# A change to a kernel

A Trainium2 kernel in raw Bass. Each change is traced through the code before it is run; then its result is given, and at the end why.

## The inputs

From the reference program:

~~~python
D_MODEL = 1024
BATCH = 1
SEQ = 512
DEPTH = 2
CTX_LEN = 256
GRID_W = 64
N_EVEN = (DEPTH + 1) // 2
N_ODD = DEPTH // 2
N_MOD = 9
D_FF = 2816
NORM_EPS = 1e-6
NEG_INF = -1e30
ROPE_BASE = 10000.0
NA_HEADS = 8
NA_HD = 64
NA_WIN_H = 8
NA_WIN_W = 16
NA_QB_W = 16
NA_KB_W = NA_QB_W + NA_WIN_W
NA_PROJ = 3 * NA_HEADS * NA_HD
DN_HEADS = 4
DN_DK = 128
DN_DV = 128
DN_CONV = 5
DN_CHUNK = 64
DN_QKV = DN_HEADS * (2 * DN_DK + DN_DV)
DN_PROJ = DN_QKV + DN_HEADS * DN_DV + 4 * DN_HEADS
EVEN_PROJ = NA_PROJ + DN_PROJ
EVEN_MIX_W = NA_HEADS * NA_HD + DN_HEADS * DN_DV
SWA_HEADS = 16
SWA_KV_HEADS = 4
SWA_HD = 64
SWA_WINDOW = 128
SWA_BLOCK = 128
ODD_PROJ = (SWA_HEADS + 2 * SWA_KV_HEADS) * SWA_HD
ODD_MIX_W = SWA_HEADS * SWA_HD
kernel_name = "hybrid_na_deltanet_swa_prefix_dit"
_drawn_inputs = setup_inputs
def setup_inputs(seed: int = 0) -> dict:
    key = jax.random.key(seed)
    ks = jax.random.split(key, 20)
    f32 = jnp.float32
    def nrm(k, shape, fan_in, gain=1.0):
        return jax.random.normal(k, shape, f32) * (gain * fan_in ** -0.5)
    dt = jnp.exp(jax.random.uniform(ks[14], (N_EVEN, 2, DN_HEADS), f32, math.log(1e-3), math.log(1e-1)))
    return {
        "x": jax.random.normal(ks[0], (BATCH, SEQ, D_MODEL), f32),
        "c": jax.random.normal(ks[1], (BATCH, D_MODEL), f32),
        "ctx": jax.random.normal(ks[2], (BATCH, CTX_LEN, D_MODEL), f32),
        "c_ctx": jax.random.normal(ks[3], (D_MODEL,), f32),
        "ada_w": nrm(ks[4], (DEPTH, D_MODEL, N_MOD * D_MODEL), D_MODEL, 0.5),
        "ada_b": 0.02 * jax.random.normal(ks[5], (DEPTH, N_MOD * D_MODEL), f32),
        "norm_g": 1.0 + 0.02 * jax.random.normal(ks[6], (DEPTH, 3, D_MODEL), f32),
        "ffn_w_up": nrm(ks[7], (DEPTH, 2, D_MODEL, 2 * D_FF), D_MODEL),
        "ffn_w_down": nrm(ks[8], (DEPTH, 2, D_FF, D_MODEL), D_FF),
        "even_w_in": nrm(ks[9], (N_EVEN, D_MODEL, EVEN_PROJ), D_MODEL),
        "even_w_out": nrm(ks[10], (N_EVEN, EVEN_MIX_W, D_MODEL), EVEN_MIX_W),
        "na_rpb": 0.1 * jax.random.normal(ks[11], (N_EVEN, NA_HEADS, 2 * NA_WIN_H - 1, 2 * NA_WIN_W - 1), f32),
        "dn_conv_w": nrm(ks[12], (N_EVEN, DN_CONV, DN_QKV), DN_CONV),
        "dn_a_log": jnp.log(jax.random.uniform(ks[13], (N_EVEN, 2, DN_HEADS), f32, 1.0, 16.0)),
        "dn_dt_bias": dt + jnp.log(-jnp.expm1(-dt)),
        "dn_norm_w": 1.0 + 0.02 * jax.random.normal(ks[15], (N_EVEN, DN_DV), f32),
        "odd_w_in": nrm(ks[16], (N_ODD, D_MODEL, ODD_PROJ), D_MODEL),
        "odd_w_out": nrm(ks[17], (N_ODD, ODD_MIX_W, D_MODEL), ODD_MIX_W),
        "swa_sink": jax.random.normal(ks[18], (N_ODD, SWA_HEADS), f32),
        "final_norm_g": 1.0 + 0.02 * jax.random.normal(ks[19], (D_MODEL,), f32),
    }
def setup_inputs(seed=0):
    import zlib
    import numpy as np
    out = dict(_drawn_inputs(seed))
    spreads = {}
    factors = {'norm_g': 7.243,
     'na_rpb': 23.609,
     'dn_norm_w': 8.0,
     'swa_sink': 8.0,
     'final_norm_g': 8.127}
    for name, (base, spread) in spreads.items():
        noise = np.random.default_rng([zlib.crc32(name.encode()), seed]).standard_normal(out[name].shape)
        drawn = base * np.exp(spread * noise) if base else spread * noise
        out[name] = __import__('jax').numpy.asarray(drawn.astype(out[name].dtype))
    for name, factor in factors.items():
        out[name] = (out[name] * factor).astype(out[name].dtype)
    return out
~~~

## The kernel

This version passes the check below. Parts that the changes do not touch are left out, as marked.

~~~python
import numpy as np
import concourse.bass as bass
from concourse import mybir
from contextlib import ExitStack
D = 1024
T_LAT, T_CTX = 512, 256
T = T_LAT + T_CTX
P = 128
KD = D // P
DEPTH = 2
N_MOD = 9
D_FF = 2816
# ... lines 13 to 15 left out
LAT, CTX = (0, T_LAT), (T_LAT, T)
NA_HEADS, DN_HEADS, SWA_HEADS, SWA_KV = 8, 4, 16, 4
HD = 64
GRID_W, ROWS = 64, T_LAT // 64
# ... lines 20 to 22 left out
RAW_SLOTS, SPLIT_SLOTS = 4, 3
ADA_BUFS = 3
ADA_FIRST = KD
# ... lines 26 to 31 stand in the diff
V_TILES = 9
LATE_NORMS = (0, 1, 2, 3, 4, 5)
TU = T + 2
AT = 512 - TU // 2 + 1
U_CTX, U_LAT = 1, 1 + T_CTX
def segments(layer, f):
    return [LAT] if (layer, f) == (DEPTH - 1, 1) else [LAT, CTX]
# ... lines 39 to 107 left out
    both = lambda kind, *r: [(kind, r[0], d, *r[1:]) for d in range(2)]
# ... lines 109 to 143 left out
RESIDUAL = ("down", "out")
# ... lines 145 to 152 left out
def build(nc, a, out, items):
# ... lines 154 to 157 left out
    slot_at = np.concatenate([[0], np.cumsum([P * k * w for _, k, w in slots])]).tolist()
    number = {x: i for i, x in enumerate(items)}
    plan = ada_plan(items)
# ... lines 161 to 167 stand in the diff
    conv_no = {x: i for i, x in enumerate([x for x in items if x[0] == "proj" and x[2] in ("dq", "dk", "dv")])}
    stage_no = {x: i for i, x in enumerate([x for x in items if x[0] == "proj" and x[2] in ("z", "nq", "nk", "nv")])}
    odd_no = {x: i for i, x in enumerate([x for x in items if x[0] == "proj" and x[1] == 1])}
    pt_act_no = {x: i + 1 for i, x in enumerate([x for x in items if x[0] == "PT" and not 16 <= x[1] < 24])}
    proj_order = [x for x in items if x[0] == "proj" and x[1] == 0]
    res_no = {x: i for i, x in enumerate([x for x in items if x[0] in RESIDUAL])}
    squares = {}
    residuals = []
    for x in items:
        if x[0] in RESIDUAL:
            residuals.append(x)
        elif x[0] == "norm" and residuals:
            for i, y in enumerate(residuals[-KD:]):
                squares[y] = (norm_no[x], i)
    norm_items = [x for x in items if x[0] == "norm"]
# ... lines 183 to 191 left out
    with ExitStack() as ctx:
        def sb(name, shape, dt=f32):
            return ctx.enter_context(nc.sbuf_tensor(name, shape, dt))
        def sem(name):
            return ctx.enter_context(nc.semaphore(name))
# ... lines 197 to 200 left out
        ada_w = [sb(f"ada_w{i}", [P, D]) for i in range(ADA_BUFS)]
        cb = sb("cb", [P, 2, D])
        ada_b = sb("ada_b", [P, DEPTH, N_MOD, KD])
        norm_g = sb("norm_g", [P, DEPTH * 3 + 1, KD])
        mod = sb("mod", [P, DEPTH, N_MOD, KD, 2])
        mean_w = sb("mean_w", [P, P])
        ones_w = sb("ones_w", [P, P])
        ident = sb("ident", [P, P])
# ... lines 209 to 214 left out
        c_cols, scale_one = sb("c_cols", [P, KD, 2]), sb("scale_one", [P, KD])
        sumsq = sb("sumsq", [P, T])
        std = sb("std", [P, T])
        rstd = sb("rstd", [P, TU])
# ... lines 219 to 230 left out
        ada_start = [tb(f"ada_start{i}", [P, D]) for i in range(ADA_FIRST)]
# ... lines 232 to 237 left out
        sg = [gb(f"sg{i}", [P, TU]) for i in range(2)]
        af = [gb(f"af{i}", [P, TU]) for i in range(2)]
# ... lines 240 to 285 left out
        y_out = [raw[k // 2][:, T_LAT * (k % 2):T_LAT * (k % 2) + T_LAT] for k in range(KD)]
# ... lines 287 to 304 left out
        psum = ctx.enter_context(nc.psum_tensor("psum", [P, 4096], f32))
        ident_loaded, const_loaded = sem("ident_loaded"), sem("const_loaded")
        c_cols_loaded, c_rows_loaded, c_rows_ready, terms_loaded = (sem(n) for n in
            "c_cols_loaded c_rows_loaded c_rows_ready terms_loaded".split())
# ... lines 309 to 315 stand in the diff
        ada_summed = sem("ada_summed")
        ada_biased = sem("ada_biased")
        hi_split, lo_split = sem("hi_split"), sem("lo_split")
        product_done = sem("product_done")
        eps_set = sem("eps_set")
        mod_ready = sem("mod_ready")
        squared, sq_summed, std_ready, rstd_ready = sem("squared"), sem("sq_summed"), sem("std_ready"), sem("rstd_ready")
        silu_done, glu_done, a_hi, a_lo = sem("silu_done"), sem("glu_done"), sem("a_hi"), sem("a_lo")
        h_updated = sem("h_updated")
        late_hi, late_lo, shift_hi, shift_lo = sem("late_hi"), sem("late_lo"), sem("shift_hi"), sem("shift_lo")
        ones_set, scaled, conv_biased, ab_biased = sem("ones_set"), sem("scaled"), sem("conv_biased"), sem("ab_biased")
        (conv_centre, conv_tap, convolved, staged, l2_squared, l2_std, l2_inv, l2_done, ab_read, gate_chain, gates_ready,
         cum_read, cum_scaled) = (sem(n) for n in
            "conv_centre conv_tap convolved staged l2_squared l2_std l2_inv l2_done ab_read gate_chain gates_ready cum_read cum_scaled".split())
        (dif_done, decay_ready, em_ready, eq_ready, lmat_done, a_ready, at_ready, qk_ready, x1_ready, y1_ready, n_ready, y_ready,
         x_ready, vb_ready, kd_ready, r_ready, qs_ready, vn_ready, s_ready, o_part, o_ready) = (sem("dn_" + n) for n in
            "dif_done decay_ready em_ready eq_ready lmat_done a_ready at_ready qk_ready x1_ready y1_ready n_ready y_ready x_ready vb_ready kd_ready r_ready qs_ready vn_ready s_ready o_part o_ready".split())
        (o_summed, o_std, o_inv, o_normed, dny_read, dny_hi, dny_lo) = (sem("dn_" + n) for n in
            "o_summed o_std o_inv o_normed y_read y_hi y_lo".split())
        z_loaded = [sem(f"z_loaded{j}") for j in range(len(zt))]
        rows_ready, rows_stored, rows_loaded = sem("rows_ready"), sem("rows_stored"), [sem(f"rows_loaded{d}") for d in range(2)]
        rotate_loaded = sem("rotate_loaded")
        masks_loaded, table_made, bias_made, nv_loaded, nqk_loaded, m8_loaded, rope_loaded = (sem(n) for n in
            "masks_loaded table_made bias_made nv_loaded nqk_loaded m8_loaded rope_loaded".split())
        bias_loaded = [sem(f"bias_loaded{i}") for i in range(3)]
        rpb_loaded, rpb_scaled, rpb_stored, bias_masked, bias_zeroed = (sem(n) for n in
            "rpb_loaded rpb_scaled rpb_stored bias_masked bias_zeroed".split())
        raw_bias_loaded = [sem(f"raw_bias_loaded{i}") for i in range(2)]
        bias_stored = [sem(f"bias_stored{i}") for i in range(2)]
        sink_scaled, sink_set, wmask_loaded = sem("sink_scaled"), sem("sink_set"), sem("wmask_loaded")
        (max_done, neg_max, exp_done, p0_normed, p1_normed, pt_first, pt_act, pt_dve, inv_done, y_hi, y_lo, v_read, odd_read, rope_mul,
         rope_done) = (sem("at_" + n) for n in
# ... lines 348 to 354 stand in the diff
            return 2 * x[1] + x[2]
        def decay_tile(st, d):
# ... lines 357 to 389 left out
        place, turn = {}, 0
        for x in items:
# ... lines 392 to 396 left out
            elif kind in ("dnV", "dnK", "dnU", "dnO"):
                place[x] = (4 + 2 * x[2], 1 if kind == "dnU" or x[:2] == ("dnO", LAST) else 2)
            elif kind == "dny":
                place[x] = (5 + 2 * (DNY.index(x[1]) % 2), 1)
            elif x[:2] == ("vt", 0):
                place[x] = (2 - 2 * (x[2] % 2), 2)
            elif kind == "S":
                place[x] = (0, 4) if x[1] >= 24 else (2 * (x[1] % 2), 2)
            elif kind == "PT":
                place[x] = (4, 3 if x[1] >= 24 else 2 if x[1] < 16 else 1)
            elif kind == "O":
                place[x] = (7 if x[1] >= 24 else 6 + group_of(x[1]) % 2, 1)
            elif x == final:
                place[x] = (0, 4)
            elif kind == "spread":
                place[x] = (4, 1)
            elif kind in ("vt", "start"):
                place[x] = (6 if kind == "start" else 4, 2)
            else:
                place[x] = {("cum",): (0, 1), ("proj", 0, "nv", 3): (2, 2)}.get(x, (2 * (turn % 4), 2))
                turn += x != ("norm", 0)
        tenants, before = {}, {}
        for x in items:
            banks = range(place[x][0], sum(place[x]))
# ... lines 421 to 427 left out
            tenants.update({b: x for b in banks})
        def banks_of(x):
# ... lines 430 to 435 stand in the diff
            if x[0] == "norm":
                return [LAT] if x[1] >= 5 else [LAT, CTX]
# ... lines 438 to 502 left out
        def scores(x, a_):
            pair = banks_of(x)
# ... lines 505 to 579 left out
        def _(sp):
            weights_asked = [0]
            def load_raw(last):
                for n in range(weights_asked[0], min(last + 1, len(slots))):
                    _, k, w = slots[n]
                    if n >= RAW_SLOTS:
                        sp.wait_ge(lo_split, n - RAW_SLOTS + 1)
                    src = a["w"][slot_at[n]:slot_at[n + 1]].rearrange("(p c) -> p c", p=P)
                    sp.dma_start(raw[n % RAW_SLOTS][:, 0:k * w], src).then_inc(raw_loaded[n % RAW_SLOTS], 16)
                weights_asked[0] = max(weights_asked[0], last + 1)
# ... lines 590 to 605 stand in the diff
            sp.dma_start(conv_w[:, :, :], a["conv_w"]).then_inc(const_loaded, 16)
            sp.dma_start(rpb_s[0:120, :], a["rpb"]).then_inc(rpb_loaded, 16)
            windows = [(o, r, hd) for o in range(3) for r in range(ROWS) for hd in range(NA_HEADS)]
# ... lines 609 to 640 left out
            def load_ada(last):
                upto = ADA_FIRST + sum(len(plan[i]) for i in plan if i <= last)
                for n in range(asked[0], upto):
                    sp.wait_ge(ada_summed, on_dve(max(ADA_FIRST, n - ADA_BUFS + 1)))
                    sp.dma_start(ada_w[n % ADA_BUFS][:, :], a["ada_w"][ada_order[n]]).then_inc(ada_loaded[n % ADA_BUFS], 16)
                asked[0] = max(asked[0], upto)
            for x in items:
# ... lines 648 to 664 left out
                if x == ("proj", 0, "dq", 0):
                    sp.wait_ge(h_updated, KD * len(PARTS))
# ... lines 667 to 703 left out
                if x[0] == "proj" and x[1] == 0:
                    k = proj_order.index(x) - 12
                    if k == 0:
                        sp.wait_ge(bias_made, 16 * 3 * ROWS * NA_HEADS)
                        sp.wait_ge(ada_summed, on_dve(ADA_FIRST + sum(len(c) for i, c in plan.items() if i < number[x])))
                        sp.dma_start(ada_w[2][:, 0:6 * P], a["m8"]).then_inc(m8_loaded, 16)
# ... lines 710 to 722 left out
                if x == ("proj", 1, "k", 0):
                    sp.wait_ge(h_updated, res_no[x_before("proj", 1)] + 1)
                    for dst, src in ((rope_c, "rope_c"), (rope_s, "rope_s"), (rope_p, "rope_p")):
                        sp.dma_start(dst[:, :], a[src]).then_inc(rope_loaded, 16)
# ... lines 727 to 734 stand in the diff
        def _(pool):
            nc.gpsimd.memset(eps[:, :], EPS).then_inc(eps_set, 1)
            nc.gpsimd.memset(rstd[:, 0:1], 1.0).then_inc(ones_set, 1)
            nc.gpsimd.memset(rstd[:, TU - 1:TU], 1.0).then_inc(ones_set, 1)
            done = [FUSED]
            def split_up_to(n_slots):
                while done[0] < min(n_slots, len(slots)):
                    n = done[0]
                    _, k, w = slots[n]
                    pool.wait_ge(lo_split, n)
                    pool.wait_ge(hi_split, n + 1)
                    nc.gpsimd.tensor_tensor(wl[n % SPLIT_SLOTS][:, 0:k * w], raw[n % RAW_SLOTS][:, 0:k * w],
                                            wh[n % SPLIT_SLOTS][:, 0:k * w].bitcast(f32), ALU.subtract).then_inc(lo_split, 1)
                    done[0] += 1
            def norm_heads(u):
                pool.wait_ge(inv_done, u + 1)
                for a_, normed in ((0, p0_normed), (1, p1_normed)):
# ... lines 752 to 757 stand in the diff
                        .then_inc(rpb_scaled, 1)
                if x[0] == "dnA":
# ... lines 760 to 763 left out
                    nc.gpsimd.tensor_tensor(below_tile(x[1], d), decay_tile(x[1], d), over_heads(STRICT[d]), ALU.mult).then_inc(em_ready, 1)
                    for y in range(2 if d == 1 else 0):
                        nc.gpsimd.tensor_tensor(query_tile(x[1], y), decay_tile(x[1], y), over_heads(U[y]), ALU.mult) \
                            .then_inc(eq_ready, 1)
                elif x[0] == "dnT":
                    d, n, b = x[2], group(x), work(x)
                    pool.wait_ge(a_ready, n + 1)
                    nc.gpsimd.tensor_tensor(dX[b][:, :, :], dA[b][:, :, :], over_heads(LEVEL[d]), ALU.mult).then_inc(x1_ready, 1)
                    pool.wait_ge(at_ready, 2 * n + 1)
                    pool.wait_ge(eq_ready, n + 1)
                    nc.gpsimd.tensor_tensor(dY[b][:, :, :], dAT[b][:, :, :], over_heads(LEVEL[1 - d]), ALU.mult).then_inc(y1_ready, 1)
# ... lines 775 to 809 left out
        def _(act):
            done = [0]
            def split_up_to(n_slots):
                while done[0] < min(n_slots, len(slots)):
                    n = done[0]
                    _, k, w = slots[n]
                    act.wait_ge(raw_loaded[n % RAW_SLOTS], 16 * (n // RAW_SLOTS + 1))
                    if n >= SPLIT_SLOTS:
                        act.wait_ge(product_done, number[slots[n - SPLIT_SLOTS][0]] + 1)
                    nc.scalar.activation(wh[n % SPLIT_SLOTS][:, 0:k * w], raw[n % RAW_SLOTS][:, 0:k * w],
                                         ACT.Copy).then_inc(hi_split, 1)
                    done[0] += 1
# ... lines 822 to 839 left out
            def o_roots(first, last):
                act.wait_ge(o_summed, last)
# ... lines 842 to 860 left out
            def late_high(x, q):
# ... lines 862 to 864 left out
                elif q == 0:
# ... lines 866 to 868 left out
                    ins.then_inc(shift_hi, 1)
# ... lines 870 to 877 left out
            def finish_product(x):
# ... lines 879 to 939 left out
                else:
# ... lines 941 to 943 left out
                    if x[2] == "k":
                        _, t, b = parts[0]
                        nc.scalar.activation(sw_k[:, x[3], T_LAT:T], t, ACT.Identity, bias=b)
# ... lines 947 to 949 left out
            def gates():
# ... lines 951 to 954 left out
                nc.scalar.activation(ea[:, :], rows[:, 0:8], ACT.Exp).then_inc(gate_chain, 1)
                act.wait_ge(gate_chain, 3)
# ... lines 957 to 974 stand in the diff
                act.wait_ge(start_shift, k + 1)
                shift_high(0, k, uh).then_inc(shift_hi, 1)
                square(0, k)
            for x in items:
                i = number[x]
                split_up_to(sum(number[y] <= i + 2 for y, _, _ in slots))
                if x[0] == "norm":
                    m = norm_no[x]
                    last = segs_of(x)[-1][1]
# ... lines 984 to 986 left out
                    if x == final:
                        nc.scalar.activation(std[:, 0:T_LAT // P], banks_of(x).rearrange("p (t c) -> p t c", c=512)[:, :, 0], ACT.Sqrt,
                                             bias=eps[:, :]).then_inc(std_ready, 1)
                        continue
                    nc.scalar.activation(std[:, 0:last], banks_of(x)[:, 0:last], ACT.Sqrt,
                                         bias=eps[:, :]).then_inc(std_ready, 1)
# ... lines 993 to 998 stand in the diff
                    if x == ("proj", 0, "nv", 0):
                        split_up_to(slot_of["proj", 0, "nv", 3] + 1)
# ... lines 1001 to 1016 left out
                elif x[0] == "dnT":
                    act.wait_ge(product_done, i + 1)
                    nc.scalar.activation(dAT[work(x)][:, :, :], pair4(banks_of(x), 0), ACT.Copy).then_inc(at_ready, 1)
# ... lines 1020 to 1023 left out
                elif x[0] == "dnY":
                    d, k, b = x[2], x[3], work(x)
                    act.wait_ge(product_done, i + 1)
                    if k < LEVELS - 1:
                        nc.scalar.activation(dY[b][:, :, :], pair4(banks_of(x), 0), ACT.Copy).then_inc(y_ready, 1)
                    else:
                        nc.scalar.activation(dY[b][even_part[d], :, odd_part[d]], quarter(x)[even_part[d]], ACT.Copy).then_inc(y_ready, 1)
# ... lines 1031 to 1037 left out
                elif x[0] == "dnU":
                    act.wait_ge(product_done, i + 1)
                    nc.scalar.activation(dVn[work(x)][:, :, :], pair4(banks_of(x), 0), ACT.Copy).then_inc(vn_ready, 1)
                elif x[0] == "vt":
                    act.wait_ge(product_done, i + 1)
                    if x[1] == 0:
# ... lines 1044 to 1047 left out
                        nc.scalar.activation(v_tile[:, tiles, :].rearrange("p c f -> p (c f)"), banks_of(x)[:, 0:w], ACT.Copy).then_inc(v_read, 1)
                    else:
                        nc.scalar.activation(sw_vt[:, 3 * x[2]:3 * x[2] + 3, :].rearrange("p c f -> p (c f)"),
                                             banks_of(x)[:, 0:6 * P], ACT.Copy).then_inc(v_read, 1)
# ... lines 1052 to 1061 left out
                elif x[0] == "PT":
                    u = x[1]
                    if x in pt_act_no:
# ... lines 1065 to 1068 left out
                        nc.scalar.activation(probT(u)[:, lo:hi, :], banks_of(x)[:, lo * P:hi * P].rearrange("p (c q) -> p c q", q=P),
                                             ACT.Copy).then_inc(pt_act, 1)
# ... lines 1071 to 1094 left out
                if x in dny_split_at:
# ... lines 1096 to 1098 left out
                    nc.scalar.activation(uh[:, 4:8, u_tile(DNY[j])], y_tile(DNY[j]), ACT.Copy).then_inc(dny_hi, 1)
                if x in squares:
                    act.wait_ge(h_updated, res_no[x] + 1)
# ... lines 1102 to 1108 left out
        def _(dve):
            def add_square(m, i):
                k = KD * m + i
                dve.wait_ge(squared, k + 1)
                if i == 0:
                    w = segs_of(norm_items[m])[-1][1]
                    nc.vector.tensor_copy(sumsq[:, 0:w], sq[0][:, 0:w]).then_inc(sq_summed, 1)
                else:
                    dve.wait_ge(sq_summed, k)
                    w = segs_of(norm_items[m])[-1][1]
                    nc.vector.tensor_tensor(sumsq[:, 0:w], sumsq[:, 0:w], sq[i % 2][:, 0:w], ALU.add).then_inc(sq_summed, 1)
            def shift_low(m, k):
                high, low = u_buffers(m)
                for v, col in ((0, TU - 1), (1, 0)):
                    ins = nc.vector.tensor_tensor(low[:, k, col:col + 1], mod[:, m // 3, 3 * (m % 3), k, v:v + 1],
                                                  high[:, k, col:col + 1].bitcast(f32), ALU.subtract)
                return ins
            def late_low(x, q):
                m, (high, low) = x[1], u_buffers(x[1])
                if m and q == 0:
                    dve.wait_ge(shift_hi, KD + late_no[m])
                    for k in range(KD):
                        ins = shift_low(m, k)
                    ins.then_inc(shift_lo, 1)
                dve.wait_ge(late_hi, KD * late_no[m] + q + 1)
                for v, (lo, hi) in enumerate((LAT, CTX)):
                    cols = u_cols(lo, hi)
                    ins = nc.vector.scalar_tensor_tensor(out=low[:, q, cols], in0=h[:, q, lo:hi],
                                                         scalar=mod[:, m // 3, 3 * (m % 3) + 1, q, v:v + 1],
                                                         in1=high[:, q, cols].bitcast(f32), op0=ALU.mult, op1=ALU.subtract)
                ins.then_inc(late_lo, 1)
            def scale_product(x):
# ... lines 1141 to 1155 left out
                if lat_only(x):
                    nc.vector.tensor_tensor(t[:, 0:T_LAT + 2], bank[:, U_LAT - 1:TU], rstd[rows_, U_LAT - 1:TU], ALU.mult).then_inc(scaled, 1)
                else:
                    nc.vector.tensor_tensor(t[:, :], bank[:, AT:AT + TU], rstd[rows_, :], ALU.mult).then_inc(scaled, 1)
# ... lines 1160 to 1180 left out
            def conv_taps(c):
# ... lines 1182 to 1184 left out
                for n, j in enumerate((0, 1, 3, 4)):
# ... lines 1186 to 1188 left out
                    for (lo, hi), t, _ in pieces(proj_order[c]):
                        first, last = lo - min(sh, 0), hi - max(sh, 0)
                        acc = cacc[c % 2][:, first:last]
                        ins = nc.vector.scalar_tensor_tensor(out=acc, in0=t[:, first + sh - lo:last + sh - lo],
                                                             scalar=conv_w[:, c, j:j + 1], in1=acc, op0=ALU.mult, op1=ALU.add)
                    ins.then_inc(conv_tap, 1)
            def gates():
# ... lines 1196 to 1199 left out
                nc.vector.scalar_tensor_tensor(out=decay[:, :, :], in0=decay[:, :, :], scalar=-1.0,
                                               in1=ea[:, :].unsqueeze(1).to_broadcast([P, STEPS, 8]),
                                               op0=ALU.mult, op1=ALU.mult).then_inc(gates_ready, 1)
            def start_gains(k):
                dve.wait_ge(start_product_done, k + 1)
# ... lines 1205 to 1212 stand in the diff
                if n:
                    dve.wait_ge(lo_split, n)
                nc.vector.tensor_tensor(wl[n][:, :], raw[n][:, :], wh[n][:, :].bitcast(f32), ALU.subtract).then_inc(lo_split, 1)
            def o_inverses(group, first, last):
                dve.wait_ge(o_std, group + 1)
                nc.vector.reciprocal(oss[:, first:last, :], oss[:, first:last, :]).then_inc(o_inv, 1)
                dve.wait_ge(o_inv, group + 1)
            def o_norms(first, last):
                for j in range(first, last):
                    oa = o_acc[:, DNY[j], :].rearrange("p (h e) -> p h e", e=P)
                    nc.vector.tensor_tensor(oa, oa, oss[:, j, :].unsqueeze(2).to_broadcast([P, 4, P]), ALU.mult).then_inc(o_normed, 1)
# ... lines 1224 to 1286 left out
            def ada_chunk(c, between=None):
                layer, t, j = c
                n = ada_no[c]
                if n < ADA_FIRST:
                    dve.wait_ge(start_loaded[n], 16)
                    w, product = ada_start[n], start_product
                else:
                    dve.wait_ge(ada_loaded[n % ADA_BUFS], 16 * ((n - ADA_FIRST - (n - ADA_FIRST) % ADA_BUFS) // ADA_BUFS + 1))
                    w, product = ada_w[n % ADA_BUFS], ada_product
                for v in range(2):
                    if v and between is not None:
                        start_gains(between)
                    if on_dve(n) + v:
                        dve.wait_ge(ada_summed, on_dve(n) + v)
                    nc.vector.scalar_tensor_tensor(out=product[:, :], in0=w[:, :], scalar=1.0, in1=cb[:, v, :],
                                                   op0=ALU.mult, op1=ALU.mult,
                                                   accum_out=mod[:, layer, t, j, v:v + 1]).then_inc(ada_summed, 1)
# ... lines 1304 to 1306 left out
            def ada_term(layer, t):
                m = term_no[layer, t]
                spread_out = lambda v: v.unsqueeze(2).to_broadcast([P, KD, 2])
                dst = mod[:, layer, t, :, :]
                dve.wait_ge(ada_summed, on_dve(ada_no[layer, t, KD - 1] + 1))
                nc.vector.tensor_tensor(dst, dst, spread_out(ada_b[:, layer, t, :]), ALU.add).then_inc(ada_biased, 1)
                dve.wait_ge(ada_biased, m + 1)
                if t % 3 == 1:
                    nc.vector.scalar_tensor_tensor(out=dst, in0=dst, scalar=1.0, in1=spread_out(norm_g[:, 3 * layer + t // 3, :]),
                                                   op0=ALU.add, op1=ALU.mult).then_inc(mod_ready, 1)
                else:
                    nc.vector.tensor_scalar(dst, dst, 1.0 if t in (0, 3, 5, 6) else 0.5, None, ALU.mult).then_inc(mod_ready, 1)
            dve.wait_ge(terms_loaded, 32)
# ... lines 1320 to 1334 stand in the diff
                shift_low(0, k).then_inc(shift_lo, 1)
            add_square(0, KD - 1)
            dve.wait_ge(const_loaded, CONSTS)
            for x in items:
                i = number[x]
                if x[0] == "norm":
                    m = norm_no[x]
                    dve.wait_ge(std_ready, m + 1)
                    if x == final:
                        nc.vector.reciprocal(rstd[:, 0:T_LAT // P], std[:, 0:T_LAT // P]).then_inc(rstd_ready, 1)
                        continue
                    for lo, hi in segs_of(x):
                        ins = nc.vector.reciprocal(rstd[:, u_cols(lo, hi)], std[:, lo:hi])
# ... lines 1348 to 1351 left out
                        for y in ahead[x[1]]:
                            finish_product(y)
# ... lines 1354 to 1360 stand in the diff
                    if x not in put_off:
                        finish_product(x)
# ... lines 1363 to 1367 left out
                elif x[0] == "abt":
                    dve.wait_ge(product_done, i + 1)
                    nc.vector.tensor_tensor(ab[:, :, :], banks_of(x)[:, 0:96].rearrange("p (t c) -> p t c", c=16),
                                            rows[:, 8:24].unsqueeze(1).to_broadcast([P, STEPS, 16]), ALU.add).then_inc(ab_read, 1)
                elif x[0] == "l2":
# ... lines 1373 to 1379 left out
                    nc.vector.scalar_tensor_tensor(out=qk, in0=l2_inverse, scalar=float(P) ** -0.5 if j < 4 else 1.0, in1=qk,
                                                   op0=ALU.mult, op1=ALU.mult).then_inc(l2_done, 1)
                elif x[0] == "cum":
# ... lines 1383 to 1387 left out
                    nc.vector.scalar_tensor_tensor(out=nbe[:, :, :], in0=beta[:, :, :], scalar=-1.0, in1=eg[:, :, :],
                                                   op0=ALU.mult, op1=ALU.mult).then_inc(cum_read, 1)
# ... lines 1390 to 1398 left out
                elif x[0] == "dnT":
# ... lines 1400 to 1402 left out
                    nc.vector.tensor_tensor(dQK[b][:, :, :], pair4(banks_of(x), 1), query_tile(x[1], d), ALU.mult).then_inc(qk_ready, 1)
                elif x[0] == "dnN":
# ... lines 1405 to 1407 left out
                    if k == 1:
                        nc.vector.tensor_tensor(rotated(dN[b][:, :, :], 2), pair4(banks_of(x), 0).rearrange("p h (g l) -> p h g l", l=8),
                                                over_heads(LEVEL[d] + 1).rearrange("p h (g l) -> p h g l", l=8), ALU.mult).then_inc(n_ready, 1)
                    elif k < LEVELS - 1:
                        if k == 2 and x[1] == 0:
                            dve.wait_ge(rotate_loaded, 32)
                        nc.vector.tensor_tensor(dNI[d][o].rearrange("p h (b x r) -> p h b x r", b=2, x=2)[:, :, :, d],
                                                quarter(x)[o].rearrange("p h (r b) -> p h b r", b=2),
                                                couple[o, k - 2, :].rearrange("p (b r) -> p b r", b=2).unsqueeze(1)
                                                .to_broadcast([HALF, 4, 2, HALF // 2]), ALU.mult).then_inc(n_ready, 1)
                    else:
                        nc.vector.tensor_scalar(dN[b][o, :, e], quarter(x)[o], -1.0, None, ALU.mult).then_inc(n_ready, 1)
# ... lines 1420 to 1423 left out
                elif x[0] == "dnV":
                    d, tile, b = x[2], SCAN[x[2]][x[1]], work(x)
                    dve.wait_ge(product_done, i + 1)
                    nc.vector.tensor_tensor(dVb[b][:, :, :], pair4(banks_of(x), 0), per_head(beta, tile, d), ALU.mult).then_inc(vb_ready, 1)
                    if x[1] < LAST:
                        dve.wait_ge(cum_scaled, 3)
                        nc.vector.tensor_tensor(dKd[b][:, :, :], pair4(banks_of(x), 1), per_head(kdec, tile, d),
                                                ALU.mult).then_inc(kd_ready, 1)
# ... lines 1432 to 1443 left out
                elif x[0] == "dny":
# ... lines 1445 to 1447 left out
                    nc.vector.scalar_tensor_tensor(out=y_tile(t), in0=pair4(banks_of(x), 0), scalar=dn_w[:, :],
                                                   in1=zt[j % len(zt)].rearrange("p (k q) -> p k q", q=P),
                                                   op0=ALU.mult, op1=ALU.mult).then_inc(dny_read, 1)
                elif x[0] == "rope":
# ... lines 1452 to 1457 left out
                    nc.vector.tensor_tensor(dst, banks_of(x)[:, 0:T_LAT], rope_s[:, :], ALU.mult).then_inc(rope_mul, 1)
                    nc.vector.tensor_tensor(xr, xr, rope_c[:, :], ALU.mult).then_inc(rope_mul, 1)
                    dve.wait_ge(rope_mul, 2 * r + 2)
                    nc.vector.tensor_tensor(dst, dst, xr, ALU.add).then_inc(rope_done, 1)
                elif x[0] == "S":
# ... lines 1463 to 1468 left out
                    if u == 24:
                        dve.wait_ge(wmask_loaded, 48)
                        nc.vector.tensor_scalar(sink8[:, :], rows[:, 24:40], float(HD) ** 0.5, None, ALU.mult).then_inc(sink_scaled, 1)
# ... lines 1472 to 1478 left out
                    nc.vector.tensor_scalar(snb[:, u, :], smx[:, u, :], -float(HD) ** -0.5, None, ALU.mult).then_inc(neg_max, 1)
# ... lines 1480 to 1495 left out
                elif x[0] == "O" and last_of_group(x[1]):
# ... lines 1497 to 1500 left out
                    for k in range(dst.shape[1]):
                        ins = nc.vector.tensor_tensor(dst[:, k], src[:, k], hi[:, k].bitcast(f32), ALU.subtract)
# ... lines 1503 to 1508 stand in the diff
                        dve.wait_ge(h_updated, res_no[x] - KD + 1)
                    for v, (lo, hi) in enumerate(segs_of(x)):
                        ins = nc.vector.scalar_tensor_tensor(out=h[:, k, lo:hi], in0=banks_of(x)[:, lo:hi],
                                                             scalar=mod[:, x[1], gate_term(x), k, v:v + 1],
                                                             in1=h[:, k, lo:hi], op0=ALU.mult, op1=ALU.add)
# ... lines 1514 to 1520 stand in the diff
                        if q == KD - 1 and norm_items[m] != final:
                            add_square(m, q)
# ... lines 1523 to 1539 left out
        def _(pe):
            def dense_step(x, k, xh, xl):
                n, pair = slot_of[x], banks_of(x)
# ... lines 1543 to 1556 left out
            def start_scale(k):
# ... lines 1558 to 1562 left out
                for q in range(KD):
                    ins = nc.tensor.matmul(start_bank(k), scale_w[k][:, P * q:P * q + P], c_cols[:, q, :],
# ... lines 1565 to 1569 left out
            for x in items:
                i = number[x]
                pair = banks_of(x)
                for y in before[x]:
                    for signal in released(y):
# ... lines 1575 to 1580 stand in the diff
                        pe.wait_ge(shift_lo, k + 1)
                        for y in fused:
                            if k == 0:
# ... lines 1584 to 1593 left out
                elif x[0] == "norm":
                    if x[1] == 0:
                        pe.wait_ge(const_loaded, CONSTS)
                        pe.wait_ge(ident_loaded, 16)
                    if x == final:
                        pe.wait_ge(sq_summed, KD * (norm_no[x] + 1) - 1)
                        for t in range(T_LAT // P):
                            nc.tensor.matmul(pair[:, 512 * t:512 * t + 1], sumsq[:, P * t:P * t + P], mean_w[:, 0:1], start=True, stop=False)
                        pe.wait_ge(squared, KD * (norm_no[x] + 1))
                        for t in range(T_LAT // P):
                            ins = nc.tensor.matmul(pair[:, 512 * t:512 * t + 1], sq[(KD - 1) % 2][:, P * t:P * t + P], mean_w[:, 0:1],
# ... lines 1605 to 1608 left out
                    for lo, hi in segs_of(x):
                        ins = nc.tensor.matmul(pair[:, lo:hi], mean_w[:, :], sumsq[:, lo:hi], start=True, stop=True)
                    ins.then_inc(product_done, 1)
# ... lines 1612 to 1619 stand in the diff
                    t_ab = out_tile(("proj", 0, "ab", 0))
                    for t in range(STEPS):
                        ins = nc.tensor.transpose(pair[:, 16 * t:16 * t + 16], t_ab[0:16, u_cols(P * t, P * t + P)], ident[0:16, 0:16])
                    ins.then_inc(product_done, 1)
                elif x in slot_of:
                    m = u_source(x)
                    ready = None
                    if x[0] in ("gate", "up", "proj") and fresh_norm[0] != m:
                        fresh_norm[0] = m
                        pe.wait_ge(shift_lo, KD + late_no[m])
# ... lines 1630 to 1811 left out
def feature_major(v):
    return v.reshape(-1, P, v.shape[-1]).transpose(1, 0, 2)
# ... lines 1814 to 1842 left out
def constants():
# ... lines 1844 to 1867 left out
    return {
        "masks": f(np.stack(masks, 1)), "couple": f(np.stack(couple, 1)), "rotate": f(np.tile(rotate[:, None, :], (1, 4, 1))), "m8": f(np.concatenate(m8, 1)), **{f"wmask{n}": f(m) for n, m in enumerate(wmask)},
        "rope_c": f(np.cos(ang)), "rope_s": f(np.sin(ang) * sign), "rope_p": f(j == (i ^ 16)),
        "ident": np.eye(P, dtype=np.float32), "ones_w": np.ones((P, P), np.float32),
        "mean_w": np.full((P, P), 1.0 / D, np.float32),
    }
def layouts(inputs, items):
    x = np.concatenate([inputs["x"][0], inputs["ctx"][0]], 0).T
    ada = inputs["ada_w"].reshape(DEPTH, D, N_MOD, KD, P).transpose(0, 2, 3, 4, 1)
    gs = np.concatenate([inputs["norm_g"].reshape(DEPTH * 3, D), inputs["final_norm_g"][None]], 0)
    parts = [feature_major(weight_of(y, n, inputs)).reshape(-1) for n, (y, _, _) in enumerate(weight_slots(items))]
    return {
# ... lines 1880 to 1885 stand in the diff
        "norm_gT": gs.reshape(-1, KD, P).transpose(2, 0, 1),
        "rows": np.concatenate([inputs["dn_a_log"][0].reshape(-1), inputs["dn_dt_bias"][0].reshape(-1), np.zeros(8, np.float32),
                                np.concatenate([inputs["swa_sink"][0][query_heads(t)] for t in range(KD)])])[None],
        "conv_w": inputs["dn_conv_w"][0].reshape(CONV, 12, P).transpose(2, 1, 0),
        "dn_w": inputs["dn_norm_w"][0][:, None],
        "rpb": np.pad(inputs["na_rpb"][0], ((0, 0), (0, 0), (16, 16))).reshape(NA_HEADS * 15, 63),
# ... lines 1892 to 1894 left out
def kernel(**inputs):
    import concourse.bacc as bacc
    from concourse.bass_utils import run_bass_kernel_spmd
    inputs = {k: np.asarray(v) for k, v in inputs.items()}
# ... lines 1899 to 1907 left out
~~~

## The check

Each version is built for the chip and then run in the instruction-level simulator with its race detector on. The run must end, and the outputs must be finite and agree with the reference within bounds. A version can fail by a data race, a semaphore race, a deadlock, NaN or inf, wrong values, a read of memory that it has not written, or a refusal by the build. The simulator fills memory that was never written with NaN and refuses most reads of bytes that still belong to an earlier tile. The race detector takes semaphore waits and drains, with what follows from them, as order. Queue order serves between TensorE's matmuls and transposes, except in the row-tile case below; on another engine it does not order a compute instruction's write after an earlier compute instruction's read, whatever the distance. It also counts as data races, when nothing orders them, two engines on one PSUM bank and 32-partition quadrant, reads included; two matmuls from different row tiles of one tiling mode into one bank and quadrant; and two Pool instructions in which different Q7 cores both read or both write the same 16 partitions, the cores being counted from each operand's start partition. A wait on an engine's compute instruction covers its earlier compute instructions. Most reads of SBUF or PSUM bytes last written under another tensor's name are refused, padding included.

## Change 1, to the kernel above

~~~diff
--- before.py
+++ after.py
@@ -26,6 +26,7 @@
 ADA_LAG = 4
 RAW_LEAD = 2
 FUSED = 3
+POOL_OUT = 2
 NEG = -1e30
 PT_LAG = 3
 PROBS = PT_LAG + 1
@@ -161,7 +162,7 @@
     ada_order = ada_chunks(0, [0]) + [c for i in sorted(plan) for c in plan[i]]
     ada_no = {c: n for n, c in enumerate(ada_order)}
     term_no = {c[:2]: n for n, c in enumerate([c for c in ada_order[ADA_FIRST:] if c[2] == KD - 1])}
-    on_dve = lambda n: 2 * n
+    on_dve = lambda n: 2 * max(n - 1, 0)
     norm_no = {x: i for i, x in enumerate([x for x in items if x[0] == "norm"])}
     glu_no = {x[1:]: i for i, x in enumerate([x for x in items if x[0] == "up"])}
     no = {kind: {x: i for i, x in enumerate([x for x in items if x[0] == kind])} for kind in {x[0] for x in items}}
@@ -309,7 +310,7 @@
         tile_loaded = [sem(f"tile_loaded{i}") for i in range(KD)]
         c_cols_ready, scale_one_set, start_gain, start_shift = (sem(n) for n in
             "c_cols_ready scale_one_set start_gain start_shift".split())
-        start_product_done = sem("start_product_done")
+        start_product_done, shift_product_done = sem("start_product_done"), sem("shift_product_done")
         raw_loaded = [sem(f"raw_loaded{i}") for i in range(RAW_SLOTS)]
         start_loaded = [sem(f"start_loaded{i}") for i in range(ADA_FIRST)]
         ada_loaded = [sem(f"ada_loaded{i}") for i in range(ADA_BUFS)]
@@ -348,7 +349,8 @@
             "max_done neg_max exp_done p0_normed p1_normed pt_first pt_act pt_dve inv_done y_hi y_lo v_read odd_read rope_mul rope_done".split())
         abs_done = sem("dn_abs_done")
         spilled_by = [sem(f"spilled_by{i}") for i in range(2)]
-        out_ready, out_stored = sem("out_ready"), sem("out_stored")
+        out_ready, out_ready_pool, out_stored = sem("out_ready"), sem("out_ready_pool"), sem("out_stored")
+        gained, spread_copied = sem("gained"), sem("spread_copied")
         def work(x):
             return 2 * (x[1] % 2) + x[2]
         def group(x):
@@ -430,6 +432,8 @@
             return psum[:, 512 * place[x][0]:512 * sum(place[x])]
         def start_bank(k):
             return banks_of(("start",))[:, 512 * (k % 2):512 * (k % 2) + 2]
+        def shift_bank():
+            return psum[:, 512 * 5:512 * 5 + 2]
         def segs_of(x):
             if x[0] in ("gate", "up", "down"):
                 return segments(x[1], x[2])
@@ -590,16 +594,18 @@
             def load_start(k):
                 sp.dma_start(scale_w[k][:, :], a["scale_w"][k]).then_inc(tile_loaded[k], 16)
                 sp.dma_start(h[:, k, :], a["xT"][:, k, :]).then_inc(tile_loaded[k], 16)
+            def load_ada_start(k):
+                sp.dma_start(ada_start[k][:, :], a["ada_w"][ada_order[k]] if k else a["shift_w"]).then_inc(start_loaded[k], 16)
             load_start(0)
+            load_ada_start(0)
+            load_raw(FUSED - 1)
+            load_start(1)
             sp.dma_start(cb[:, :, :].rearrange("p v d -> p (v d)"), a["c_rows"].to_broadcast([P, 2 * D])).then_inc(c_rows_loaded, 16)
-            for k in range(KD):
-                if k == 1:
-                    load_raw(FUSED - 1)
-                if k:
-                    load_start(k)
-                else:
-                    load_raw(0)
-                sp.dma_start(ada_start[k][:, :], a["ada_w"][ada_order[k]]).then_inc(start_loaded[k], 16)
+            load_ada_start(1)
+            for k in range(2, KD):
+                load_start(k)
+                load_ada_start(k)
+            sp.dma_start(ident[:, :], a["ident"]).then_inc(ident_loaded, 16)
             for dst, src in ((mean_w, "mean_w"), (ones_w, "ones_w"), (dn_w, "dn_w")):
                 sp.dma_start(dst[:, :], a[src]).then_inc(const_loaded, 16)
             sp.dma_start(rows[:, :], a["rows"].to_broadcast([P, 40])).then_inc(const_loaded, 16)
@@ -727,8 +733,11 @@
                     sp.wait_ge(ada_summed, on_dve(len(ada_order)))
                     for i in range(3):
                         sp.dma_start(wmask[i], a[f"wmask{i}"]).then_inc(wmask_loaded, 16)
-            for i in range(KD):
-                sp.wait_ge(out_ready, i + 1)
+            for i in (2, 3, 0, 4, 5, 6, 1, 7):
+                if i < POOL_OUT:
+                    sp.wait_ge(out_ready_pool, i + 1)
+                else:
+                    sp.wait_ge(out_ready, i - POOL_OUT + 1)
                 sp.dma_start(out[i], y_out[i]).then_inc(out_stored, 16)
             sp.wait_ge(out_stored, 16 * KD)
         @block.gpsimd
@@ -752,6 +761,15 @@
                     nc.gpsimd.tensor_scalar(prob(u, a_), prob(u, a_), srec[:, u, a_:a_ + 1], 1.0, ALU.mult, ALU.mult).then_inc(normed, 1)
             for x in items:
                 split_up_to(sum(number[y] <= number[x] + 2 for y, _, _ in slots))
+                if x == ("spread",):
+                    for k in range(POOL_OUT):
+                        pool.wait_ge(h_updated, res_no[residuals[k - KD]] + 1)
+                        nc.gpsimd.tensor_scalar(sg[k][:, 0:T_LAT], h[:, k, 0:T_LAT], norm_g[:, 3 * DEPTH, k:k + 1], 1.0, ALU.mult, ALU.mult) \
+                            .then_inc(gained, 1)
+                    pool.wait_ge(gained, POOL_OUT)
+                    pool.wait_ge(spread_copied, 1)
+                    for k in range(POOL_OUT):
+                        nc.gpsimd.tensor_tensor(y_out[k], sg[k][:, 0:T_LAT], af[0][:, 0:T_LAT], ALU.mult).then_inc(out_ready_pool, 1)
                 if x == ("norm", 0):
                     pool.wait_ge(rpb_loaded, 16)
                     nc.gpsimd.tensor_scalar(rpb_s[0:120, :], rpb_s[0:120, :], float(HD) ** 0.5, 1.0, ALU.mult, ALU.mult) \
@@ -957,18 +975,20 @@
                 nc.scalar.activation(sp_a[:, :, :], sp_e[:, :, :], ACT.Ln, bias=1.0).then_inc(gate_chain, 1)
                 nc.scalar.activation(beta[:, :, :], ab[:, :, 8:16], ACT.Sigmoid).then_inc(gate_chain, 1)
             act.dma_start(c_cols[:, :, :], a["c_cols"]).then_inc(c_cols_loaded, 16)
-            act.dma_start(ident[:, :], a["ident"]).then_inc(ident_loaded, 16)
             act.dma_start(ada_b[:, :, :, :], a["ada_bT"]).then_inc(terms_loaded, 16)
             act.dma_start(norm_g[:, :, :], a["norm_gT"]).then_inc(terms_loaded, 16)
             act.wait_ge(c_cols_loaded, 16)
             nc.scalar.activation(c_cols[:, :, :], c_cols[:, :, :], ACT.Silu).then_inc(c_cols_ready, 1)
             for k in range(KD):
+                if k == 0:
+                    split_up_to(1)
                 act.wait_ge(tile_loaded[k], 32)
                 late_high(norm_items[0], k)
                 if k == 0:
+                    split_up_to(FUSED)
+                if k == 1:
                     act.wait_ge(c_rows_loaded, 16)
                     nc.scalar.activation(cb[:, :, :], cb[:, :, :], ACT.Silu).then_inc(c_rows_ready, 1)
-                    split_up_to(FUSED)
                 if k == KD - 1:
                     act.wait_ge(eps_set, 1)
                     nc.scalar.activation(std[:, 0:1], eps[:, :], ACT.Sqrt)
@@ -993,6 +1013,9 @@
                     if x[1] in late_no:
                         for y in ahead[x[1]]:
                             finish_product(y)
+                elif x == ("spread",):
+                    act.wait_ge(product_done, i + 1)
+                    nc.scalar.activation(af[0][:, 0:T_LAT], banks_of(x)[:, 0:T_LAT], ACT.Copy).then_inc(spread_copied, 1)
                 elif x in scaled_no:
                     if x not in put_off:
                         finish_product(x)
@@ -1205,8 +1228,13 @@
                 nc.vector.tensor_scalar(mod[:, 0, 1, k, :], start_bank(k), scale_one[:, k:k + 1], norm_g[:, 0, k:k + 1],
                                         ALU.add, ALU.mult).then_inc(start_gain, 1)
             def start_shifts(k):
-                dve.wait_ge(ada_summed, on_dve(k + 1))
-                nc.vector.tensor_scalar(mod[:, 0, 0, k, :], mod[:, 0, 0, k, :], ada_b[:, 0, 0, k:k + 1], None,
+                term = mod[:, 0, 0, k, :]
+                if k:
+                    dve.wait_ge(ada_summed, on_dve(k + 1))
+                else:
+                    dve.wait_ge(shift_product_done, 1)
+                    term = shift_bank()
+                nc.vector.tensor_scalar(mod[:, 0, 0, k, :], term, ada_b[:, 0, 0, k:k + 1], None,
                                         ALU.add).then_inc(start_shift, 1)
             def low_split(n):
                 dve.wait_ge(hi_split, n + 1)
@@ -1320,15 +1348,21 @@
             nc.vector.tensor_scalar(scale_one[:, :], ada_b[:, 0, 1, :], 1.0, None, ALU.add).then_inc(scale_one_set, 1)
             dve.wait_ge(scale_one_set, 1)
             start_gains(0)
+            low_split(0)
             late_low(norm_items[0], 0)
+            low_split(1)
+            start_shifts(0)
+            low_split(2)
+            dve.wait_ge(shift_hi, 1)
+            shift_low(0, 0).then_inc(shift_lo, 1)
+            start_gains(1)
+            late_low(norm_items[0], 1)
+            add_square(0, 0)
             dve.wait_ge(c_rows_ready, 1)
-            for k in range(KD):
-                ada_chunk(ada_order[k], k or None)
+            for k in range(1, KD):
+                ada_chunk(ada_order[k], k if k > 1 else None)
                 start_shifts(k)
-                if k == 0:
-                    for n in range(FUSED):
-                        low_split(n)
-                else:
+                if k > 1:
                     add_square(0, k - 1)
                     late_low(norm_items[0], k)
                 dve.wait_ge(shift_hi, k + 1)
@@ -1354,7 +1388,7 @@
                 elif x[0] == "spread":
                     dve.wait_ge(product_done, i + 1)
                     dve.wait_ge(lo_split, len(slots))
-                    for k in range(KD):
+                    for k in range(POOL_OUT, KD):
                         nc.vector.scalar_tensor_tensor(out=y_out[k], in0=h[:, k, 0:T_LAT], scalar=norm_g[:, 3 * DEPTH, k:k + 1],
                                                        in1=banks_of(x)[:, 0:T_LAT], op0=ALU.mult, op1=ALU.mult).then_inc(out_ready, 1)
                 elif x in scaled_no:
@@ -1503,6 +1537,9 @@
                     ins.then_inc(y_lo, 1)
                 elif x[0] in RESIDUAL:
                     k = x[-1]
+                    last = x == residuals[-1]
+                    if last:
+                        add_square(squares[x][0], KD - 2)
                     dve.wait_ge(product_done, i + 1)
                     dve.wait_ge(mod_ready, term_no[x[1], gate_term(x)] + 1)
                     if res_no[x] >= KD:
@@ -1514,7 +1551,7 @@
                     ins.then_inc(h_updated, 1)
                     if x in squares:
                         m, q = squares[x]
-                        if q:
+                        if q and not last:
                             add_square(m, q - 1)
                         if norm_items[m][1] in late_no:
                             late_low(norm_items[m], q)
@@ -1575,6 +1612,11 @@
                         pe.wait_ge(*signal)
                 if x == ("start",):
                     start_scale(0)
+                    pe.wait_ge(start_loaded[0], 16)
+                    for q in range(KD):
+                        ins = nc.tensor.matmul(shift_bank(), ada_start[0][:, P * q:P * q + P], c_cols[:, q, :],
+                                               start=q == 0, stop=q == KD - 1)
+                    ins.then_inc(shift_product_done, 1)
                     start_scale(1)
                     for k in range(KD):
                         pe.wait_ge(late_lo, k + 1)
@@ -1612,8 +1654,7 @@
                 elif x[0] == "spread":
                     pe.wait_ge(rstd_ready, len(norm_items))
                     for t in range(T_LAT // P):
-                        ins = nc.tensor.matmul(pair[:, P * t:P * t + P], rstd[:, t:t + 1].to_broadcast([P, P]), ident[:, :],
-                                               start=True, stop=True)
+                        ins = nc.tensor.transpose(pair[:, P * t:P * t + P], rstd[:, t:t + 1].to_broadcast([P, P]), ident[:, :])
                     ins.then_inc(product_done, 1)
                 elif x[0] == "abt":
                     pe.wait_ge(ab_biased, 1)
@@ -1880,6 +1921,7 @@
         "xT": feature_major(x),
         "c_cols": feature_major(np.stack([inputs["c"][0], inputs["c_ctx"]], 1)),
         "c_rows": np.stack([inputs["c"][0], inputs["c_ctx"]]).reshape(1, 2 * D),
+        "shift_w": feature_major(inputs["ada_w"][0][:, 0:P]).reshape(P, D),
         "scale_w": np.stack([feature_major(inputs["ada_w"][0][:, D + P * j:D + P * j + P]).reshape(P, D) for j in range(KD)]),
         "ada_w": ada,
         "ada_bT": inputs["ada_b"].reshape(DEPTH, N_MOD, KD, P).transpose(3, 0, 1, 2),
~~~

### Trace

1. Diff in order.
- `POOL_OUT = 2`; `on_dve` becomes `2 * max(n - 1, 0)`, the scale of `ada_summed`.
- New semaphores: `shift_product_done`, `out_ready_pool`, `gained`, `spread_copied`. New `shift_bank()`: bank 5, columns 0:2.
- SP: start loads reordered, `ada_start[0]` filled from `shift_w`, `ident` load moved here from ACT; output stores in order 2, 3, 0, 4, 5, 6, 1, 7.
- Pool at `spread`: writes `sg[0..1]`, reads `af[0]`, writes `y_out[0..1]`.
- ACT: splits and `cb` Silu move in the start loop; a copy of the `spread` bank into `af[0]` is new.
- DVE: `start_shifts(0)` reads bank 5, start prologue unrolled, `spread` loop starts at 2, `add_square` moved earlier for the last residual.
- PE: shift product in bank 5; `spread` uses `transpose`.
- Host: `shift_w`.

2. `on_dve`. Chunk 0 no longer runs on DVE, and chunks 1, 2, 3 begin at counts 0, 2, 4. Chunk 1 has v=0 with no wait and v=1 with a wait for 1. `start_shifts(1)` waits for 2, which is chunk 1 complete; `start_shifts(7)` waits for 14. `load_ada` first waits `on_dve(8)` = 14, and 7 chunks give 14. The arithmetic agrees in every printed use.

3. Is the shift product the right number? `shift_w` is [p, q, m] from `ada_w[0][:, 0:P]`, and `c_cols` is [p, q, v]. Eight matmuls, q=0 with start and q=7 with stop, contract 1024 rows into [128, 2]. `ada_order[0]` is (0, 0, 0), whose columns are 0:128. The later `ada_b[:, 0, 0, 0:1]` add matches. PE waits `start_loaded[0]` for 16; `start_scale(0)` ahead of it in the same queue consumes the same `c_cols`, though its waits are left out. Declaration of `shift_w` as a DRAM input lies in lines left out.

4. Does bank 5 collide with the fused products? Turn 2 would place a fused product in banks 4 and 5. PE reaches `for y in fused` only after `pe.wait_ge(shift_lo, k + 1)`. `shift_low(0, 0)` follows `dve.wait_ge(shift_hi, 1)`, ACT's increment follows `act.wait_ge(start_shift, k + 1)`, and that signal is the DVE instruction reading bank 5. The read therefore finishes before any fused write. Reuse of `ada_start[0]` behind `ada_summed` is likewise later than DVE's wait for `shift_product_done`.

5. Start order, run by hand. ACT at k=0: `split_up_to(1)`, `late_high` for tile 0, `split_up_to(3)`, wait `start_shift` 1, `shift_high`, square 0. DVE: `start_gains(0)`, `low_split(0)` on `hi_split` 1, `late_low` 0, `low_split(1)`, `start_shifts(0)` on PE, `low_split(2)`, `shift_hi` 1, `shift_low`, then `start_gains(1)`, fed by `start_scale(1)`, which is issued with no dependence on DVE's later work. ACT at k=1: `late_high` 1, then `cb` Silu, then wait for `start_shift` 2. DVE's chunk 1 needs `c_rows_ready`, which ACT gives before that wait. No cycle appears.

6. Squares at the start. `add_square` runs for 0 in the prologue, 1 to 6 at k=2 to 7, and 7 after the loop, eight in sequence. At k=2 it waits `squared` 2, made by ACT at the end of its k=1 trip. That agrees with the `sq_summed` waits.

7. `ident` on SP. Its printed wait is `pe.wait_ge(ident_loaded, 16)` at `("norm", 0)`, ahead of every printed use by `abt` and `spread`. `CONSTS` is not touched, because `ident` increments its own semaphore.

8. Last residual. `add_square(m, 6)` waits `squared` 8m+7, which ACT signals after residual 6's `h_updated`. Residual 6 itself did `add_square(m, 5)`. Residual 7 then skips with `not last`. PE's final norm waits `KD * (norm_no[x] + 1) - 1`, seven sums, so the count stands.

9. Pool's `sg` and `y_out`. `h_updated` for the first of the last `KD` residuals implies a finished down product, which contracts the finished activations, so old `sg` users are past; whether other names share the `sg` or `af` bytes is in lines left out. `gained` reaches 2 before `sg` is read. For `y_out[0..1]` in `raw[0]`, does Pool's own earlier `lo_split` read stay ordered before the write? `pool.wait_ge(spread_copied, 1)` implies the ACT copy, hence PE's spread product, hence every weight product, each needing its slot's `lo_split`. That closes the write after read. Pool's operands are all SBUF, and its scalar form is the one `norm_heads` uses.

10. Stores. DVE increments `out_ready` 1 to 6 for tiles 2 to 7; SP waits `i - 1` for those and `out_ready_pool` 1 and 2 for tiles 0 and 1. Eight stores give 128. The counts match.

11. `spread` on PE: an fp32 `transpose` of the broadcast column writes `rstd` values along the free axis of every row, [128, 128] for each t, into bank 4, since `place` gives `(4, 1)`. Output dtype equals input dtype.

12. Who reads bank 4 now? ACT: `act.wait_ge(product_done, i + 1)` followed by `nc.scalar.activation(af[0][:, 0:T_LAT], banks_of(x)[:, 0:T_LAT], ACT.Copy)`. DVE: `dve.wait_ge(product_done, i + 1)`, `dve.wait_ge(lo_split, len(slots))`, then six `scalar_tensor_tensor` with `in1=banks_of(x)[:, 0:T_LAT]`. Both cover all 512 columns of bank 4 in all four quadrants. Is one ordered after the other?

13. `spread_copied` is waited on only by Pool. `lo_split` reaches `len(slots)` before the last product, so it adds no order after the ACT copy. ACT has no wait on `out_ready`. Both engines are released by the same `product_done` increment, and no printed line separates them; both branches stand complete in the diff. The Trainium skill's PSUM page says that ScalarE and VectorE reading one bank and quadrant at once raise `PSUM_COLLISION`, reads against reads included, often with wrong data. The check counts such a pair as a data race.

14. Weighing. The start rewrite, the counts and the Pool output path close on printed lines. The unordered ACT and DVE reads of bank 4 at `spread` hold on every schedule, since no semaphore path joins them. No earlier fault shows. The forecast is a data race reported on the PSUM bank holding the `spread` result.

Verdict before the run: it fails with a data race (chance of passing: 5 in 100).

### Result

The version failed with a data race.

~~~text
PsumBankConflict: PSUM bank conflict (core 0): DVE READ(psum) and the earlier Activation READ(psum) both use PSUM bank 4, partitions 0-31, and nothing orders them: the earlier instruction is Activation instruction #1491 and engine DVE is only synchronized with Activation instructions through #1490.
Prior Instruction I-5760 : ACT Activation wait:S[product_done]>=814 out=[dt.float32@af0_set:[[770, 128], [1, 512]]] in=[dt.float32@psum_set+2048:[[4096, 128], [1, 512]], 0, 1, 0] func=ActivationFunctionType.Copy  update:S[spread_copied]++1
Current Instruction I-10107 : DVE TensorScalarPtr wait:S[lo_split]>=329 out=[dt.float32@raw1_set:[[1024, 128], [1, 512]]] in=[dt.float32@h_set+1536:[[6144, 128], [1, 512]], dt.float32@norm_g_set+50:[[56, 128], [1, 1]], dt.float32@psum_set+2048:[[4096, 128], [1, 512]]] op0=AluOpType.mult reverse0=False op1=AluOpType.mult reverse1=False apply_transpose=False is_tensor_scalar_addr=False is_scalar_tensor_tensor=True is_tensor_tensor_scan=False negate_second_output=False  update:S[out_ready]++1
~~~

## Trying a fix

Steps 12 and 13 found it: the message's ACT Copy into `af0_set` and the DVE instruction updating `out_ready` both read PSUM bank 4, with DVE synchronized only through Activation #1490, one short of #1491. A repair must make DVE wait for `spread_copied`.

~~~diff
--- before.py
+++ after.py
@@ -1389,4 +1389,5 @@
                     dve.wait_ge(product_done, i + 1)
                     dve.wait_ge(lo_split, len(slots))
+                    dve.wait_ge(spread_copied, 1)
                     for k in range(POOL_OUT, KD):
                         nc.vector.scalar_tensor_tensor(out=y_out[k], in0=h[:, k, 0:T_LAT], scalar=norm_g[:, 3 * DEPTH, k:k + 1],
~~~

The wait puts all six DVE reads of bank 4 after the ACT copy. ACT needs only `product_done` in that branch, so no cycle appears, and `spread_copied` reaches exactly 1, a count Pool also waits for. PE writes nothing to the bank after `spread`. The remaining risk is a second fault hidden by the first, in the reuse of `sg`, `af` or `raw[0]`, part of which rests on left-out lines. Chance of passing: 88 in 100.

The patched version passed the check.

The run confirms that one wait before DVE's six reads passes the check; the patched version was not run on a chip. It cures the fault, giving up only the overlap of ACT's copy with DVE's multiplies. "A repair must make DVE wait for `spread_copied`" is too narrow: separate banks, or ACT's copy waiting for DVE's sixth `out_ready`, would also part the readers. That PE writes nothing there afterwards rests partly on left-out lines.

## Why change 1 failed

The deciding rule is the check's and the one on the Trainium skill's PSUM page: two engines on one bank and quadrant collide, reads against reads included. Before the change, DVE was the only printed reader of the `spread` result, so its wait for PE's `product_done` sufficed. A chip would be harmed when the reads overlap, as the shared release makes likely (not run): the page gives an error status and mostly wrong data for colliding readers.

The trace in hindsight. The forecast was right, and steps 12 and 13 decided it.

The recounts hold: `on_dve(8)` is 14, `out_ready` runs 1 to 6, and the last `add_square` waits for 8m+7.

The patched version keeps the start rewrite, the Pool output path and the store order unchanged, so its pass settles those doubts for the simulator. Step 3 (declaration of `shift_w`, waits inside `start_scale`) and step 9 (other names over the `sg` and `af` bytes) rested on left-out lines, as they said.

To carry over. When a change gives a PSUM result a second reader on another engine, look for an order between the two readers, by one wait or a chain of them, or for separate banks or separate 32-partition quadrants. A shared wait on the producer does not order one reader against the other, and two reads of one bank and quadrant can collide.
